# A change to a kernel

A Trainium2 kernel in Tile. Each change is traced through the code before it is run; then its result is given, and at the end why.

## The inputs

From the reference program:

~~~python
D_MODEL = 1024
BATCH = 1
SEQ = 1024
DEPTH = 1
GRID_W = 64
CTX_LEN = 256
D_MIX = D_MODEL
N_GROUPS = 4
D_GROUP = D_MIX // N_GROUPS
CONV_WIDTH = 31
FNET_HEADS = 4
FNET_HEAD_DIM = D_GROUP // FNET_HEADS
NA_HEADS = 4
NA_HEAD_DIM = D_GROUP // NA_HEADS
NA_WIN_ROWS = 8
NA_WIN_COLS = 16
NA_QBLOCK_COLS = 16
NA_KBLOCK_COLS = NA_QBLOCK_COLS + NA_WIN_COLS
SSM_GROUP_CH = 16
SSM_GROUPS = D_GROUP // SSM_GROUP_CH
SSM_STATE = 64
D_FF = 4 * D_MODEL
EPS = 1e-6
COLS_CONV = 2 * D_GROUP
COLS_FNET = D_GROUP
COLS_NA = 3 * D_GROUP
COLS_SSM = D_GROUP
IN_COLS = COLS_CONV + COLS_FNET + COLS_NA + COLS_SSM
kernel_name = "hybrid_parallel_group_dit_block"
_first_inputs = setup_inputs
_narrow_inputs = setup_inputs
~~~

The reference program's inputs, by name, type and shape:

~~~text
x: float32 [1, 1024, 1024]
c: float32 [1, 1024]
ctx: float32 [1, 256, 1024]
c_ctx: float32 [1024]
w_mod: float32 [1, 1024, 6144]
b_mod: float32 [1, 6144]
g_norm_mix: float32 [1, 1024]
w_in: float32 [1, 1024, 1792]
conv_w_dw: float32 [1, 31, 256]
conv_b_dw: float32 [1, 256]
conv_ln_g: float32 [1, 256]
conv_ln_b: float32 [1, 256]
conv_w_pw: float32 [1, 256, 256]
conv_b_pw: float32 [1, 256]
fnet_w: float32 [1, 256, 256]
fnet_b: float32 [1, 256]
na_rpb: float32 [1, 4, 15, 31]
ssm_a_re: float32 [1, 2, 16, 64]
ssm_a_im: float32 [1, 2, 16, 64]
ssm_log_dt: float32 [1, 2, 16]
ssm_b_re: float32 [1, 2, 16, 64, 16]
ssm_b_im: float32 [1, 2, 16, 64, 16]
ssm_c_re: float32 [1, 2, 16, 16, 64]
ssm_c_im: float32 [1, 2, 16, 16, 64]
ssm_d: float32 [1, 256]
ssm_w_glu: float32 [1, 256, 512]
ssm_b_glu: float32 [1, 512]
g_group: float32 [1, 1024]
w_out: float32 [1, 1024, 1024]
b_out: float32 [1, 1024]
g_norm_mlp: float32 [1, 1024]
w_ff1: float32 [1, 1024, 4096]
b_ff1: float32 [1, 4096]
w_ff2: float32 [1, 4096, 1024]
b_ff2: float32 [1, 1024]
g_final: float32 [1024]
~~~

## The kernel

This version passes the check below. Parts that the changes do not touch are left out, as marked.

~~~python
from contextlib import ExitStack
import numpy as np
import concourse.bass as bass
import concourse.tile as tile
from concourse import mybir
F32 = mybir.dt.float32
F32R = mybir.dt.float32r
I32 = mybir.dt.int32
AF = mybir.ActivationFunctionType
ALU = mybir.AluOpType
AX = mybir.AxisListType
PSUM = bass.MemoryType.PSUM
DRAM = bass.MemoryType.DRAM
P = 128
T = 1024
H = 512
TC = 256
EPS = 1e-6
MAGIC = 12582912.0
TWO_PI = 6.2831845
PI_ = 3.14159225
NQ = 190
COLS = {}
# ... lines 24 to 30 left out
NCOLS = _n
CST = {}
# ... lines 33 to 37 left out
NCST = _n
def ap(t, off, pat):
    return bass.AP(tensor=t.tensor, offset=t.offset + off, ap=[list(p) for p in pat])
def body(tc, A, out, dbg=None):
    nc = tc.nc
    V, S, G, PE, SP = nc.vector, nc.scalar, nc.gpsimd, nc.tensor, nc.sync
    dbg = dbg or {}
    NG, NS, NM, NF, NA = False, False, True, False, True
    es = ExitStack()
    def open_pool(name, side=None, space=None, stack=None):
        kw = dict(name=name, bufs=1)
        if space is not None:
            kw["space"] = space
        if side is not None:
            kw["side"] = side
        if space is not DRAM:
            kw["reuse_waits"] = "tile"
        return (stack or es).enter_context(tc.tile_pool(**kw))
    def tap(name, src):
        if name in dbg:
            SP.dma_start(dbg[name], src)
# ... lines 59 to 61 left out
    wts = open_pool("wts", "left", stack=low)
    gv = open_pool("gv", "left", stack=low)
# ... lines 64 to 66 left out
    cur = {}
    def psum_phase(**tags):
        if cur:
            cur["stack"].close()
        cur["stack"] = ExitStack()
        cur["pool"] = open_pool("psum", space=PSUM, stack=cur["stack"])
        cur["tags"] = tags
    def ps_tile(tag, name, n=512):
        return cur["pool"].tile([P, n], F32, name=name, tag=tag, bufs=cur["tags"][tag])
    def mm_tile(name="mm"):
        return ps_tile("mm", name)
    def at_tile(name="at"):
        return ps_tile("at", name)
    psum_phase(mm=2, at=4, gv=1, gn=1)
    cols = const.tile([P, NCOLS], F32, name="cols")
    SP.dma_start(cols, A["cols"])
    ident = const.tile([P, P], F32, name="ident")
    SP.dma_start(ident, A["cst"][:, 0:P])
    cst = clow.tile([P, NCST - P], F32, name="cst")
    SP.dma_start(cst, A["cst"][:, P:])
    def C(name, i=0, n=1):
        o, w = COLS[name]
        return cols[:, o + i:o + i + n]
    def K(name):
        o, w = CST[name]
        return cst[:, o - P:o - P + w]
    inv256 = clow.tile([P, P], F32, name="inv256")
    V.memset(inv256, 1.0 / 256)
    invc = const.tile([P, 2], F32, name="invc")
    V.memset(invc[:, 0:1], 1.0 / 1024)
    V.memset(invc[:, 1:2], 1.0 / 256)
    epsc = const.tile([P, 1], F32, name="epsc")
    V.memset(epsc, EPS)
    mod = const.tile([P, 6, 8, 2], F32, name="mod")
    gsc = const.tile([P, 8, 2], F32, name="gsc")
    gsc2 = const.tile([P, 8], F32, name="gsc2")
    gb2 = const.tile([P, 8], F32, name="gb2")
    sT = clow.tile([P, 8, 32], F32, name="sT")
    V.memset(sT, 0.0)
    cc = C("cc", 0, 16)
    cth = const.tile([P, 16], F32, name="cth")
    S.activation(cth, cc, AF.Tanh, scale=0.5)
    V.scalar_tensor_tensor(sT[:, :, 0:2], cth.rearrange("p (k v) -> p k v", v=2), 1.0,
                           cc.rearrange("p (k v) -> p k v", v=2), ALU.add, ALU.mult)
    def gemv(pool, wm, n, place, pt=None):
        pg = (pt or at_tile)("pg")
        for k in range(8):
            q = k % 4
            PE.matmul(pg[32 * q:32 * q + 32, :n], sT[:, k, :], wm(k), start=k < 4, stop=k >= 4,
                      skip_group_check=True)
        rows = pool.tile([P, n], F32, name="gv_rows", tag="gv_rows", bufs=2)
        S.copy(rows, pg[:, :n])
        pc = (pt or at_tile)("pc")
        for b in range(n // P):
            PE.matmul(pc[:, 2 * b:2 * b + 2], rows[:, b * P:(b + 1) * P], K("sel"), start=True, stop=True)
        for b in range(n // P):
            place(b, pc[:, 2 * b:2 * b + 2])
    def set_mod(t, k, src):
        V.tensor_scalar(mod[:, t, k, :src.shape[-1]], src, 0.5, C("b_mod", t * 8 + k), ALU.mult, ALU.add)
    def rsqrt(pool, src, n, scale=1.0):
        rt = lambda name, dt=F32: pool.tile([P, 4], dt, name=name, tag=name, bufs=2)[:, :n]
# ... lines 128 to 139 left out
    def rstd_col(pool, pt, acc, n, wi, newton=True):
        nb = n // P
        pa = pt("pa")
        for b in range(nb):
            PE.matmul(pa[:, b:b + 1], acc[:, b * P:(b + 1) * P], invc[:, wi:wi + 1], start=True, stop=True)
        if not newton:
            sd = pool.tile([P, 4], F32, name="sd", tag="sd", bufs=2)
            S.activation(sd[:, :nb], pa[:, :nb], AF.Sqrt, bias=epsc)
            rc = pool.tile([P, 4], F32, name="rc", tag="rc", bufs=2)
            V.reciprocal(rc[:, :nb], sd[:, :nb])
            return rc
        return rsqrt(pool, pa[:, :nb], nb)
    def rstd_row(pt, rc, n):
        pb = pt("pb")
        for b in range(n // P):
            PE.matmul(pb[:, b * P:(b + 1) * P], rc[:, b:b + 1].to_broadcast([P, P]), ident, start=True, stop=True)
        return pb
    def rstd_bc(pool, acc, n, wi, pt, newton=True):
        return rstd_row(pt, rstd_col(pool, pt, acc, n, wi, newton), n)
    def sumsq(pool, xs, n, eng=V):
        acc = pool.tile([P, n], F32, name="acc", tag="sqa", bufs=2)
        for k in range(8):
            if k == 0:
                S.activation(acc, xs[k], AF.Square)
            else:
                sq = pool.tile([P, n], F32, name="sq", tag="nt", bufs=3)
                S.activation(sq, xs[k], AF.Square)
                eng.tensor_tensor(acc, acc, sq, ALU.add)
        return acc
    def normchunk(pool, x, n, g, sh, pb, name, tag, hpool):
        t = pool.tile([P, n], F32, name="nt", tag="nt", bufs=3)
        V.scalar_tensor_tensor(t, x, g, pb[:, :n], ALU.mult, ALU.mult)
        nb = 32 if tag == "h" else 16
        hi = hpool.tile([P, n], F32R, name=name + "h", tag=tag, bufs=nb)
        S.activation(hi, t, AF.Identity, bias=sh)
        lo = hpool.tile([P, n], F32R, name=name + "l", tag=tag, bufs=nb)
        V.scalar_tensor_tensor(lo, t, sh, hi.bitcast(F32), ALU.add, ALU.subtract)
        return hi, lo
    def modnorm(pool, acc, xs, n, gcol, scol, name, tag, hpool, order=range(8)):
        pb = rstd_bc(pool, acc, n, 0, at_tile, NM)
        hl_ = {k: normchunk(pool, xs[k], n, gcol(k), scol(k), pb, name, tag, hpool) for k in order}
        return [hl_[k][0] for k in range(8)], [hl_[k][1] for k in range(8)]
    def load_w(src, lo_eng=None, name="w"):
        raw = wts.tile([P, 8, P], F32, name="wraw", tag="wraw", bufs=3)
        SP.dma_start(raw, src)
        hi = wts.tile([P, 8, P], F32R, name="whi", tag="whi", bufs=3)
        S.activation(hi, raw, AF.Copy)
        lo = wts.tile([P, 8, P], F32R, name="wlo", tag="wlo", bufs=3)
        (lo_eng or G).tensor_tensor(lo, raw, hi.bitcast(F32), ALU.subtract)
        return hi, lo
    def mm3(o, pairs):
        n = len(pairs)
        for i, (sh, sl, mh, ml) in enumerate(pairs):
            PE.matmul(o, sh, mh, start=i == 0, stop=False)
            PE.matmul(o, sh, ml, start=False, stop=False)
            PE.matmul(o, sl, mh, start=False, stop=i == n - 1)
    def split(dst_hi, dst_lo, src, lo_eng=None):
        S.activation(dst_hi, src, AF.Copy)
        (lo_eng or G).tensor_tensor(dst_lo, src, dst_hi.bitcast(F32), ALU.subtract)
    def group_norm_d(pool, g, src, dst):
        sq = [pool.tile([P, H], F32, name="gsq", tag="gsq", bufs=2) for _ in range(2)]
        for m in range(2):
            S.activation(sq[m], src[m], AF.Square)
        V.tensor_tensor(sq[0], sq[0], sq[1], ALU.add)
        rs = rstd_bc(pool, sq[0], H, 1, lambda name: ps_tile("gn", name), NG)
        for m in range(2):
            V.scalar_tensor_tensor(src[m], src[m], C("g_group", 2 * g + m), rs, ALU.mult, ALU.mult)
            SP.dma_start(dst[m], src[m])
    qk_d = dram.tile([512, T], F32, name="qk_d")
    kc_d = dram.tile([256, TC], F32, name="kc_d")
    v_d = dram.tile([T, 256], F32, name="v_d")
    vc_d = dram.tile([TC, 256], F32, name="vc_d")
    u_d = dram.tile([2, P, T], F32, name="u_d")
    us_d = dram.tile([256, 8, 160], F32, name="us_d")
    kb = dram.tile([16, 16, 15, 16], F32, name="kb")
    ys_d = dram.tile([256, 8, P], F32, name="ys_d")
    yg_d = dram.tile([2, 2, P, T], F32, name="yg_d")
    st = ExitStack()
    p1 = open_pool("p1", "left", stack=st)
    xt = []
    def load_x(hf):
        x = [p1.tile([P, 2, H], F32, name="x", tag="x", bufs=8) for _ in range(4)]
        for q in range(4):
            SP.dma_start(x[q], A["xT"][:, 2 * q:2 * q + 2, hf * H:(hf + 1) * H])
        xt.append([x[k // 2][:, k % 2, :] for k in range(8)])
    hh, hl = [[], []], [[], []]
    def norm_x(hf, pb, k):
        a_, b_ = normchunk(p1, xt[hf][k], H, gsc[:, k, 0:1], mod[:, 0, k, 0:1], pb, "x", "h", hp)
        hh[hf].append(a_)
        hl[hf].append(b_)
    pbs = []
    for hf in range(2):
        load_x(hf)
        pbs.append(rstd_bc(p1, sumsq(p1, xt[hf], H, (V, G)[hf]), H, 0, at_tile, NS))
    FIRST = (12, 13, 8)
    cw = {}
    def load_wm(k):
        r = [p1.tile([P, 4, 256], F32, name="wm", tag="wm", bufs=3),
             wts.tile([P, 4, 256], F32, name="wm", tag="wraw", bufs=3)]
        for q in range(2):
            SP.dma_start(r[q], A["wmodA"][k][:, 4 * q:4 * q + 4, :])
        return lambda k_: r[k_ // 4][:, k_ % 4, :]
    for k in range(8):
        gemv(p1, load_wm(k), 256, lambda b, src, k=k: set_mod(b, k, src))
        V.tensor_scalar(gsc[:, k, :], mod[:, 1, k, :], 1.0, C("g_mix", k), ALU.add, ALU.mult)
        if k < 3:
            cw[FIRST[k]] = load_w(A["w_in"][FIRST[k]], V)
        for hf in range(2):
            norm_x(hf, pbs[hf], k)
    st.close()
    cts = ExitStack()
    xp = open_pool("ctxp", "left", stack=cts)
    mod_state = [0, None]
    MODS = 16
    gvp = ps_tile("gv", "gvp")
    def mods(n):
        for _ in range(n):
            i, rows = mod_state
            if i < MODS:
                wm = wts.tile([P, 8, P], F32, name="wmB", tag="wraw", bufs=3)
                SP.dma_start(wm, A["wmodB"][i])
                pg = gvp[:, i % 2 * P:i % 2 * P + P]
                for k in range(8):
                    q = k % 4
                    PE.matmul(pg[32 * q:32 * q + 32, :], sT[:, k, :], wm[:, k, :], start=k < 4, stop=k >= 4,
                              skip_group_check=True)
            if rows is not None:
                t, k = divmod(i - 1, 8)
                c0 = 2 * P + 2 * (i - 1)
                PE.matmul(gvp[:, c0:c0 + 2], rows, K("sel"), start=True, stop=True, skip_group_check=True)
                if k == 7:
                    V.scalar_tensor_tensor(mod[:, 2 + t], gvp[:, c0 - 14:c0 + 2].rearrange("p (k v) -> p k v", v=2), 0.5,
                                           C("b_mod", (2 + t) * 8, 8)[:, :, None].to_broadcast([P, 8, 2]),
                                           ALU.mult, ALU.add)
            mod_state[1] = None
            if i < MODS:
                mod_state[0], mod_state[1] = i + 1, gv.tile([P, P], F32, name="gv_rows", tag="gv_rows", bufs=2)
                S.copy(mod_state[1], pg)
    def x_steps(w, hf, done, tag="mm"):
        o = ps_tile(tag, "mm")
        for k in range(8):
            for i, (a_, b_) in enumerate(((w[0], hh), (w[0], hl), (w[1], hh))):
                PE.matmul(o, a_[:, k, :], b_[hf][k], start=k == 0 and i == 0, stop=k == 7 and i == 2)
                yield
        done(o)
    def x_tile(w, hf, tag="mm"):
        r = []
        for _ in x_steps(w, hf, r.append, tag):
            pass
        return r[0]
    def e2_tile(name):
        return xp.tile([P, H], F32, name=name, tag="e2", bufs=4)
    def ev_ssm(m, hf, o):
        t = e2_tile("pS").rearrange("p (j c) -> p j c", j=8)
        S.copy(t[:, ::-1, :], o.rearrange("p (c j) -> p j c", j=8))
        S.dma_start(us_d[m * P:(m + 1) * P, :, 32 + hf * 64:96 + hf * 64], t)
    def ev_k(ti, hf, o):
        t = e2_tile("kt")
        S.copy(t, o)
        S.dma_start(qk_d[(ti - 6) * P:(ti - 5) * P, hf * H:(hf + 1) * H], t)
    def ev_q(ti, hf, o):
        t = qt_[ti][:, hf * H:(hf + 1) * H]
        S.copy(t.rearrange("p (j r c) -> p j r c", j=4, c=16), o.rearrange("p (r j c) -> p j r c", j=4, c=16))
        S.dma_start(qk_d[(ti - 6) * P:(ti - 5) * P, hf * H:(hf + 1) * H], t)
    def ev_u(ti, hf, o):
        t = e2_tile("ut")
        S.copy(t, o)
        S.dma_start(u_d[ti - 4, :, hf * H:(hf + 1) * H], t)
    ctt = []
    for k in range(8):
        ctt.append(xp.tile([P, TC], F32, name="ctt", tag="hc", bufs=16))
        SP.dma_start(ctt[k], A["ctxT"][:, k, :])
    for hf in range(2):
        for ti in FIRST:
            o = x_tile(cw[ti], hf, "gn" if ti == 8 else "mm")
            if ti >= 12:
                ev_ssm(ti - 12, hf, o)
            else:
                ev_k(ti, hf, o)
            if hf == 1:
                mods(2)
    ch, cl = modnorm(xp, sumsq(xp, ctt, TC), ctt, TC,
                     lambda k: gsc[:, k, 1:2], lambda k: mod[:, 0, k, 1:2], "c", "hc", xp)
    def c_tile(w):
        o = mm_tile()
        mm3(o[:, :TC], [(w[0][:, k, :], w[1][:, k, :], ch[k], cl[k]) for k in range(8)])
        return o
    for m in range(2):
        o = c_tile(cw[12 + m])
        pC = xp.tile([P, 8, 32], F32, name="pC", tag="pC", bufs=1)
        S.copy(pC[:, ::-1, :], o[:, :TC].rearrange("p (c j) -> p j c", j=8))
        S.dma_start(us_d[m * P:(m + 1) * P, :, 0:32], pC)
    def k_ctx(ti):
        o = c_tile(cw[ti])
        kc = xp.tile([P, TC], F32, name="kc", tag="pC", bufs=1)
        S.copy(kc, o[:, :TC])
        S.dma_start(kc_d[(ti - 8) * P:(ti - 7) * P, :], kc)
# ... lines 337 to 341 left out
    def tn(name, pool=None):
        return (pool or tp).tile([P, 16], F32, name="t_" + name)
    E_ = G
# ... lines 345 to 347 left out
    def expparts(x, pre):
# ... lines 349 to 358 left out
        ni = tp.tile([P, 16], I32, name="t_" + pre + "i")
# ... lines 360 to 362 left out
    def tt(o, a, b, op, eng=None):
        (eng or E_).tensor_tensor(o, a, b, op)
        return o
    are, aim = C("are", 0, 16), C("aim", 0, 16)
# ... lines 367 to 375 left out
    def frac(x):
        E_.tensor_scalar(kk, x, MAGIC, MAGIC, ALU.add, ALU.subtract)
        tt(x, x, kk, ALU.subtract)
# ... lines 379 to 385 left out
    S.activation(sn, tau, AF.Sin, scale=TWO_PI)
    S.activation(s2, tau, AF.Sin, scale=PI_)
    tt(cm, s2, s2, ALU.mult)
    E_.tensor_scalar(cm, cm, -2.0, 1.0, ALU.mult, ALU.mult)
    pw_r = tp.tile([P, 10, 16], F32, name="pw_r")
    pw_i = tp.tile([P, 10, 16], F32, name="pw_i")
# ... lines 392 to 412 left out
    def cmul(orr, oi, ar_, ai_, br_, bi_, shape, tg, eng, neg_i=False):
        def tmp_():
            if shape is None:
                return sp.tile([P, 2, 160], F32, name="cm", tag="ss", bufs=4).rearrange(
                    "p a b -> p (a b)")[:, :256].rearrange("p (a b) -> p a b", a=16)
            return tp.tile(shape, F32, name="cm", tag=tg, bufs=2)
# ... lines 419 to 428 left out
    def powstep(lo, n, base):
        bc = lambda t: t[:, base, None, :].to_broadcast([P, n, 16])
        cmul(pw_r[:, lo:lo + n, :], pw_i[:, lo:lo + n, :], bc(pw_r), bc(pw_i),
             pw_r[:, lo - base:lo - base + n, :], pw_i[:, lo - base:lo - base + n, :], [P, n, 16], f"pt{n}", E_)
# ... lines 433 to 436 left out
    pa_r = sp.tile([P, 10, 16], F32, name="pa_r")
    pa_i = sp.tile([P, 10, 16], F32, name="pa_i")
    pb_r = sp.tile([P, 8, 16], F32, name="pb_r")
    pb_i = sp.tile([P, 8, 16], F32, name="pb_i")
    for dst, src in ((pa_r, pw_r), (pa_i, pw_i)):
        V.tensor_copy(dst[0:64], src[0:64])
        V.tensor_copy(dst[64:128], src[64:128, ::-1, :])
    for dst, src in ((pb_r, pw_r), (pb_i, pw_i)):
# ... lines 445 to 455 left out
    bn = [sp.tile([P, 2, 160], F32, name="bn", tag="ss", bufs=4).rearrange("p a b -> p (a b)")[:, :256]
          for _ in range(2)]
    cn = sp.tile([P, 2, 256], F32, name="cn")
# ... lines 459 to 463 left out
    bb_r = sp.tile([P, 16, 16], F32, name="bb_r")
    bb_i = sp.tile([P, 16, 16], F32, name="bb_i")
    cmul(bb_r, bb_i, bc16(zr), bc16(zi), b3(bn[0]), b3(bn[1]), None, "ss", G)
    tst.close()
    bm = sp.tile([P, 2, 16, 32], F32, name="bm")
# ... lines 469 to 471 left out
    GB = 2
    NB_ = 16 // GB
# ... lines 474 to 476 left out
    def tmp(name, w, tag):
        return sp2.tile([P, GB, w], F32, name=name, tag=tag, bufs=2)
    def tms(name, w):
        return sp.tile([P, GB, w], F32, name=name, tag="ss", bufs=4)
    cx_ = sp.tile([P, 2, GB, 240], F32, name="cx_")
    G.memset(cx_, 0.0)
    def ssm_setup(b):
# ... lines 484 to 495 left out
        ca = sp.tile([P, 2, GB, 160], F32, name="ca", tag="ca", bufs=3)
# ... lines 497 to 505 left out
        pk = at_tile("pk")
        fw, bw = slice(0, 64), slice(64, 128)
        S.copy(cx_[fw, :, :, 112:240], ca[fw, :, :, 0:128])
        S.copy(cx_[bw, :, :, 0:128], ca[bw, :, :, 32:160])
        for g in range(GB):
            for i in range(2):
                PE.matmul(pk[32 * g:32 * g + 32, 0:240], bm[:, i, g0 + g, :], cx_[:, i, g, :],
                          start=i == 0, stop=i == 1, skip_group_check=True)
        kt_ = sp.tile([32 * GB, 240], F32, name="kt_", tag="kt_", bufs=2)
        S.copy(kt_, pk[:32 * GB, :240])
        V.scalar_tensor_tensor(kt_[:, 112:128], K("idk")[:32 * GB], C("ssm_d", b)[:32 * GB],
                               kt_[:, 112:128], ALU.mult, ALU.add)
        tz = sp.tile([P, GB, P], F32, name="tz", tag="tz", bufs=3)
# ... lines 519 to 522 left out
        wt = sp.tile([P, GB, 2, P], F32, name="wt", tag="wt", bufs=3)
        pt = at_tile("pt")
        for g in range(GB):
            for i in range(2):
                PE.transpose(pt[:, (2 * g + i) * P:(2 * g + i + 1) * P], wn[i][:, g, :], ident)
        S.copy(wt.rearrange("p a b c -> p (a b c)"), pt[:, :2 * GB * P])
        return ca, tz, wt
    def ssm_tables(b):
        g0 = GB * b
        ph, p2 = [sp2.tile([P, GB, NQ], F32, name=n, tag=n, bufs=1) for n in ("ph", "p2")]
# ... lines 533 to 541 left out
        snt = sp2.tile([P, GB, NQ], F32, name="snt", tag="sn", bufs=2)
        cst_ = sp2.tile([P, GB, NQ], F32, name="cst_", tag="cs_", bufs=2)
        S.activation(fl(snt), fl(ph), AF.Sin, scale=-TWO_PI)
        S.activation(fl(p2), fl(ph), AF.Sin, scale=PI_)
# ... lines 546 to 548 left out
    def ssm_main(b, ca, tz, wt, snt, cst_):
        g0 = GB * b
        U = sp2.tile([P, GB, 192], F32, name="U", tag="U", bufs=2)
# ... lines 552 to 554 left out
        Ss = sp2.tile([P, 2, GB, NQ], F32, name="Ss", tag="Ss", bufs=2)
# ... lines 556 to 570 left out
        for i, src in ((0, r1), (1, r3)):
# ... lines 572 to 576 left out
        xs = slice(31, 159)
# ... lines 578 to 584 left out
        py = at_tile("py")
# ... lines 586 to 602 left out
    cw[9] = load_w(A["w_in"][9])
    for hf in range(2):
# ... lines 605 to 607 left out
    for ti in (4, 5):
        w = load_w(A["w_in"][ti])
        for hf in range(2):
# ... lines 611 to 616 left out
    for tb in range(10):
# ... lines 618 to 628 left out
        vt = xp.tile([P, 256], F32, name="vt", tag="vt", bufs=1)
# ... lines 630 to 639 left out
    for m in range(2):
        v = cp.tile([P, T + 30], F32, name=f"cv{m}")
# ... lines 642 to 644 left out
    wdw = cp.tile([P, 62], F32, name="wdw")
    V.tensor_scalar(wdw, C("w_dw", 0, 62), 0.5, None, ALU.mult)
    def conv_in(m):
        w = load_w(A["w_in"][2 + m])
        gth = [cp.tile([P, H], F32, name="cth", tag="csq", bufs=2) for _ in range(2)]
        for hf in range(2):
            S.activation(gth[hf], x_tile(w, hf), AF.Tanh, scale=0.5)
        w = load_w(A["w_in"][m])
        for hf in range(2):
            V.scalar_tensor_tensor(vs[m][:, 15 + hf * H:15 + (hf + 1) * H], gth[hf], 1.0, x_tile(w, hf),
                                   ALU.add, ALU.mult)
# ... lines 656 to 659 left out
    q4 = lambda name, dt=F32: sh.tile([P, T], dt, name=name, tag="q4", bufs=9)
# ... lines 661 to 667 left out
    bg = gp.tile([P, 4], F32, name="bg")
    V.tensor_scalar(bg, C("b_glu", 0, 4), 0.5, None, ALU.mult)
    yv = ap(ys_d, 0, [[T, P], [P * T, 2], [1, T]])
    for hf in range(2):
        sl = slice(hf * H, (hf + 1) * H)
        ysb = h2(q4("ysb"))
        SP.dma_start(ysb, yv[:, :, sl])
# ... lines 675 to 677 left out
        for m in range(2):
            og, oa = at_tile("og"), at_tile("oa")
            for o, c in ((og, 2 + m), (oa, m)):
                cs_ = slice(c * P, (c + 1) * P)
                mm3(o, [(gh[:, k, cs_], glo[:, k, cs_], yh[:, k], yl[:, k]) for k in range(2)])
            th = gp.tile([P, H], F32, name="gth", tag="gth", bufs=4)
            S.activation(th, og, AF.Tanh, scale=0.5, bias=bg[:, 2 + m:3 + m])
            a1 = gp.tile([P, H], F32, name="ga", tag="gsq", bufs=2)
            S.activation(a1, oa, AF.Identity, scale=0.5, bias=bg[:, m:m + 1])
            V.scalar_tensor_tensor(th, th, 1.0, a1, ALU.add, ALU.mult)
            ths.append(th)
# ... lines 689 to 694 left out
    fwr = gp.tile([P, 2, 256], F32, name="fwr", tag="gsq", bufs=2)
    SP.dma_start(fwr, A["w_fnet"])
    fwh = gp.tile([P, 2, 256], F32R, name="fwh")
    fwl = gp.tile([P, 2, 256], F32R, name="fwl")
# ... lines 699 to 718 left out
    pz5 = at_tile("pz5")
    for m in range(2):
        PE.matmul(pz5[0:1, m * P:(m + 1) * P], ut[m][:, H:H + 1], K("bdc"), start=True, stop=True)
    S.copy(z5, pz5[0:1, :256])
    Z = []
    for par in range(2):
        z = q4("Z").rearrange("p (q t c) -> p q t c", q=2, t=2)
        for q in range(2):
            pz = at_tile("pz")
            ts_ = slice(256 * q + par, 256 * q + 256, 2)
            for m in range(2):
                for i, (u, t) in enumerate(((ue, K("bdc")), (uo, K("bds")))):
                    PE.matmul(pz[:, i * 256 + m * P:i * 256 + (m + 1) * P], u[m][:, ts_], t, start=True, stop=True)
            S.copy(z[:, q].rearrange("p a b -> p (a b)"), pz)
        Z.append(z)
    fh, fl_, ws = [], [], []
    for m in range(2):
        ms = slice(m * P, (m + 1) * P)
        pp, pq = at_tile("pp"), at_tile("pq")
        for par in range(2):
            o = pp[:, 256 * par:256 * par + 256]
            for q in range(2):
                PE.matmul(o, Z[par][:, q, 0, ms], dft[0][:, 2 * par + q, :], start=q == 0, stop=par == 1 and q == 1,
# ... lines 742 to 744 left out
        for par in range(2):
            o = pq[:, 256 * par:256 * par + 255 + par]
            for q in range(2):
                PE.matmul(o, Z[par][:, q, 1, ms], dft[1][:, 2 * par + q, 0:255 + par], start=q == 0, stop=q == 1,
# ... lines 749 to 755 left out
        pp, pq = ws[m]
        ws[m] = w = q4("ab")
        S.copy(w[:, 0:H], pp)
        S.copy(w[:, H:T], pq)
    for m in range(2):
        w = ws[m]
        a_, b_ = gp.tile([P, H], F32, name="fa", tag="gsq", bufs=2), gp.tile([P, H], F32, name="fb", tag="gsq", bufs=2)
# ... lines 763 to 780 left out
    for hf in range(2):
        sl = slice(hf * H, (hf + 1) * H)
        yf = q4("yf").rearrange("p (m c) -> p m c", m=2)
        for m in range(2):
            ms = slice(m * P, (m + 1) * P)
            o = at_tile("fo")
            mm3(o, [(fwh[:, k, ms], fwl[:, k, ms], fh[k][:, sl], fl_[k][:, sl]) for k in range(2)])
            S.activation(yf[:, m, :], o, AF.Identity, bias=C("b_fnet", m))
        if "y_f0" in dbg:
# ... lines 790 to 795 left out
    for ti in (6, 7):
        qt_[ti] = q4("qt")
        w = load_w(A["w_in"][ti])
        for hf in range(2):
# ... lines 800 to 802 left out
    vcx = ka.tile([P, 2, 256], F32, name="vcx")
    SP.dma_start(vcx, ap(vc_d, 0, [[256, P], [P * 256, 2], [1, 256]]))
    bts = []
    for jc in range(3):
        bts.append(ka.tile([P, 1024], F32, name=f"bt{jc}"))
        G.memset(bts[jc][:, 384:640], 0.0)
    JC, C0 = (0, 1, 1, 2), (0, 8, 24, 32)
    NU = 32
    heads, windows, state = {}, {}, {}
    unit = lambda n: (n // 16, n // 4 % 4, n % 4)
    def prep_bias(q):
        if q < 8:
            rh, hd = q // 4, q % 4
            windows[q] = ka.tile([P, 12, 48], F32, name="wt_", tag="wt_", bufs=2)
            SP.dma_start(windows[q], A["rpb"][hd, :, 4 - 4 * rh:16 - 4 * rh, :])
# ... lines 818 to 827 left out
        S.activation(qs, qr, AF.Copy, scale=-0.125)
        V.scalar_tensor_tensor(qs[64:128], qr[64:128], -0.125, qs[64:128].bitcast(F32), ALU.mult, ALU.subtract)
        heads[q] = kh, kl, qs
    def prep_values(p, j):
        rh, pr = divmod(p, 2)
        vw = ka.tile([P, 3, P], F32, name="vw", tag="vw", bufs=4)
        for r in range(4):
            SP.dma_start(vw[32 * r:32 * r + 32],
                         ap(v_d, (rh * 256 + r * 64 + C0[j]) * 256 + pr * P, [[256, 32], [4 * 64 * 256, 3], [1, P]]))
        state["vw", p, j] = vw
    def bias(n):
        rh, hd, j = unit(n)
        jc, side = JC[j], hd % 2
        t = bts[jc][:, 640 * side:640 * side + 384].rearrange("p (r c) -> p r c", c=32)
        b0 = (16, 8, 0)[jc]
        G.tensor_tensor(t, K("colm")[:, None, jc * 32:(jc + 1) * 32].to_broadcast([P, 12, 32]),
                        windows[n // 4][:, :, b0:b0 + 32], ALU.subtract)
        G.tensor_tensor(t, t, K("rowm")[:, rh * 12:rh * 12 + 12, None].to_broadcast([P, 12, 32]), ALU.add)
# ... lines 846 to 856 left out
    NP_TAPS = 9
    accs = [None, None]
    def tap_steps(m, hf):
        if hf == 0:
            accs[m] = cp.tile([P, T], F32, name="cacc", tag="c4", bufs=2)
        o_ = hf * H
        acc = accs[m][:, o_:o_ + H]
        w = lambda k: wdw[:, m * 31 + k:m * 31 + k + 1]
        x = lambda k: vs[m][:, o_ + k:o_ + k + H]
        pacc = cp.tile([P, H], F32, name="pacc", tag="csq", bufs=2)
        S.activation(pacc, x(0), AF.Copy, scale=w(0))
        V.tensor_scalar(acc, x(NP_TAPS), w(NP_TAPS), C("b_dw", m), ALU.mult, ALU.add)
        done = 1
        for n, k in enumerate(range(NP_TAPS + 1, 31)):
            if done < NP_TAPS and done * (30 - NP_TAPS) <= n * NP_TAPS:
                t = cp.tile([P, H], F32, name="ptmp", tag="csq", bufs=2)
# ... lines 873 to 881 left out
    for hf in range(2):
# ... lines 883 to 888 left out
    gl.close()
    psum_phase(S=2, T=1, mm=1, ch=1)
    mp = open_pool("mix", "left", stack=cs)
    csq = lambda name, dt=F32: mp.tile([P, H], dt, name=name, tag="lsq", bufs=5)
    X = [[None] * 8, [None] * 8]
    gt1 = lambda k: mod[:, 2, k, 0:1]
    gt2 = lambda k: mod[:, 5, k, 0:1]
    gb1 = const.tile([P, 8], F32, name="gb1")
    V.tensor_tensor(gb1, mod[:, 2, :, 0], C("b_out", 0, 8), ALU.mult)
    def load_res(hf):
        for q in range(4):
            x = resp[hf].tile([P, 2, H], F32, name="X", tag="X", bufs=4)
            SP.dma_start(x, A["xT"][:, 2 * q:2 * q + 2, hf * H:(hf + 1) * H])
            for i in range(2):
                k = 2 * q + i
                X[hf][k] = x[:, i, :]
                V.tensor_scalar(X[hf][k], X[hf][k], gb1[:, k:k + 1], None, ALU.add)
    gt_ = {}
    def g_tiles(g, hf, m):
        gt_[g, hf, m] = [gt_p.tile([P, H], F32R, name=n_, tag="g", bufs=16) for n_ in ("gh", "gl")]
        return gt_[g, hf, m]
    def g_load(g, hf, ms=(0, 1)):
        for m in ms:
            hi, lo = g_tiles(g, hf, m)
            raw = csq("graw")
            if g == 1:
                SP.dma_start(raw, yg_d[0, m, :, hf * H:(hf + 1) * H])
                split(hi, lo, raw, V)
            else:
                raw = raw.rearrange("p (i c) -> p i c", i=8)
                SP.dma_start(raw, yg_d[1, m].rearrange("p (i c) -> p i c", i=8)[:, :, 64 * hf:64 * hf + 64])
                perm = lambda t: t.rearrange("p (c i) -> p i c", i=8)
                split(perm(hi), perm(lo), raw, V)
# ... lines 922 to 935 left out
    def ch_tile(name):
        return ps_tile("ch", name)
    def rstd_steps(pool, sqs, out):
        rc = rstd_col(pool, ch_tile, sqs[0], H, 1, NA)
        yield
        out.append(rstd_row(ch_tile, rc, H))
    lnc = mp.tile([P, 4], F32, name="lnc")
    pwh = mp.tile([P, 2, 256], F32R, name="pwh")
    pwl = mp.tile([P, 2, 256], F32R, name="pwl")
    def ln_setup():
        V.tensor_scalar(lnc[:, 0:2], C("ln_g", 0, 2), 0.5, None, ALU.mult)
        V.tensor_scalar(lnc[:, 2:4], C("ln_b", 0, 2), 0.5, None, ALU.mult)
        pwr = csq("pwr").rearrange("p (k c) -> p k c", k=2)
        SP.dma_start(pwr, A["w_pw"])
        V.tensor_scalar(pwr, pwr, 0.5, None, ALU.mult)
        split(pwh, pwl, pwr)
# ... lines 952 to 1001 left out
    yna = [apool.tile([P, 4, 256], F32, name=f"yna{rh}") for rh in range(2)]
    ssq = apool.tile([P, 2, 4], F32, name="ssq")
    pT = ps_tile("T", "p_t", 1024)
    def na_steps(rh):
        y = yna[rh]
        for j in range(4):
            t = apool.tile([P, 640], F32, name="nsq", tag="ptt", bufs=2)
# ... lines 1009 to 1014 left out
        for m in range(2):
# ... lines 1016 to 1021 left out
            t = apool.tile([P, 640], F32, name="ntk", tag="ptt", bufs=2)[:, :H]
# ... lines 1023 to 1025 left out
    def scores(n):
        rh, hd, j = unit(n)
        kh, kl, qs = heads[n // 4]
        jc, c0, side = JC[j], C0[j], hd % 2
        if j == 0:
            state["st", n // 4] = apool.tile([P, 12], F32, name="st_", tag="st_", bufs=3)
# ... lines 1032 to 1034 left out
        s_ = ps_tile("S", "p_s", 1024)[:, 128 + side * 128:768 + side * 128]
# ... lines 1036 to 1043 left out
        pr_ = apool.tile([P, 640], F32, name="pr_", tag="pr_", bufs=2)
        V.tensor_tensor_reduce(pr_, s_, bts[jc][:, 384 * side:384 * side + 640], scale=1.0, scalar=1e30, op0=ALU.add,
                               op1=ALU.min, accum_out=st_[:, j:j + 1])
        S.activation(pr_, pr_, AF.Exp, scale=-1.0, bias=st_[:, j:j + 1], accum_out=st_[:, 4 + j:5 + j])
# ... lines 1048 to 1054 left out
    def transposes(n):
        pr_ = state["p", n]
        for i in range(5):
            PE.transpose(pT[:, i * P:(i + 1) * P], pr_[:, i * P:(i + 1) * P], ident)
        ptt = apool.tile([P, 640], F32, name="ptt", tag="ptt", bufs=2)
        S.copy(ptt, pT[:, :640])
        state["t", n] = ptt
# ... lines 1062 to 1077 left out
    def bulk_steps():
        yield from w_steps(3, 0)
        yield from w_steps(1, 0)
        yield from w_steps(0, 0)
        yield from w_steps(2, 0)
    def taps():
        for hf in range(2):
            yield from tap_steps(1, hf)
    def mod_steps():
        for i in range(mod_state[0], 32, 2):
            wm = []
            for q in range(2):
                wm.append(wts.tile([P, 8, P], F32, name="wmB", tag="wraw", bufs=3))
                SP.dma_start(wm[q], A["wmodB"][i + q])
            yield
            pg = ch_tile("pg")
            rows = []
            for q in range(2):
# ... lines 1096 to 1099 left out
                rows.append(gv.tile([P, P], F32, name="gv_rows", tag="gv_rows", bufs=2))
                S.copy(rows[q], pg[:, q * P:(q + 1) * P])
            yield
            pc = ch_tile("pc")
# ... lines 1104 to 1109 left out
    GL = {19: (3, 1, (0,)), 21: (3, 1, (1,)), 23: (1, 1, (0,)), 25: (1, 1, (1,))}
# ... lines 1111 to 1114 left out
    TAPS = 9
# ... lines 1116 to 1122 left out
    FILL, START = 6, 4
    def fill(n, it=bulk):
        for _ in range(n):
            next(it, None)
# ... lines 1127 to 1157 left out
    psum_phase(mm=3, at=5)
# ... lines 1159 to 1167 left out
    def mid_norm(hf, pool, tag):
        nh[hf], nl[hf] = mods_of(hf, pool, tag)
        for k in range(8):
            S.activation(X[hf][k], X[hf][k], AF.Identity, bias=gb2[:, k:k + 1])
    ORDER = (6, 7, 2, 3, 0, 1, 4, 5)
    def w_part(o, w, cs_, first, last):
        for c in cs_:
            hi, lo = gt_[c // 2, 1, c % 2]
            PE.matmul(o, w[0][:, c, :], hi, start=first and c == cs_[0], stop=False)
            PE.matmul(o, w[0][:, c, :], lo, start=False, stop=False)
            PE.matmul(o, w[1][:, c, :], hi, start=False, stop=last and c == cs_[-1])
    def w_close(k, o):
        V.scalar_tensor_tensor(X[1][k], o, gt1(k), X[1][k], ALU.mult, ALU.add)
    held = []
# ... lines 1182 to 1189 left out
    for k in range(3, 8):
        w = load_w(A["w_outk"][k])
        o = mm_tile()
        w_part(o, w, ORDER, True, True)
        w_close(k, o)
    mid_norm(0, hm0, "hm")
    mid_norm(1, gt_p, "g")
    tap("xm0", X[0][0])
    NU2 = 16
    def w_split(a, b=None, op=None):
        if b is not None:
            v = wf.tile([P, 4, P], F32, name="ws", tag="ws", bufs=1)
            G.tensor_tensor(v, a, b, op)
            a = v
        hi = wf.tile([P, 4, P], F32R, name="w2h", tag="w2h", bufs=4)
        lo = wf.tile([P, 4, P], F32R, name="w2l", tag="w2l", bufs=4)
        S.activation(hi, a, AF.Copy)
        G.tensor_tensor(lo, a, hi.bitcast(F32), ALU.subtract)
        return hi, lo
    def w1_load(f):
        r = []
        for i in range(2):
            r.append(wf.tile([P, 4, P], F32, name="w1r", tag="w1r", bufs=5))
            SP.dma_start(r[i], A["w_ff1"][f, :, 4 * i:4 * i + 4])
        return r
    def w2_load(u, p):
        t = wf.tile([P, 4, P], F32, name="w2r", tag="w2r", bufs=2)
        SP.dma_start(t, A["w_ff2"][u, p])
        return w_split(t)
    def prod(o, w, b, start=True):
        for k in range(4):
            for i, (a_, m_) in enumerate(((w[0], b[k][0]), (w[0], b[k][1]), (w[1], b[k][0]))):
                PE.matmul(o, a_[:, k, :], m_, start=start and k == 0 and i == 0, stop=k == 3 and i == 2,
                          skip_group_check=True)
    def f_tile():
        return fin.tile([P, H], F32, name="ft", tag="ft", bufs=4)
    def activate(t, f, src=None):
        S.activation(t, t if src is None else src, AF.Relu, bias=C("b_ff1", f))
        S.activation(t, t, AF.Square)
        hi = fin.tile([P, H], F32R, name="fh", tag="fh", bufs=4)
        lo = fin.tile([P, H], F32R, name="fl", tag="fl", bufs=4)
        S.activation(hi, t, AF.Copy)
        V.tensor_tensor(lo, t, hi.bitcast(F32), ALU.subtract)
        return hi, lo
    def ff2(k, hf, w, hid):
        o = mm_tile("f2")
        mm3(o, [(w[0][:, 2 * (k % 2) + f, :], w[1][:, 2 * (k % 2) + f, :], *hid[f, hf]) for f in range(2)])
        x = X[hf][k]
        V.scalar_tensor_tensor(x, o, gt2(k), x, ALU.mult, ALU.add)
    B = lambda hf, k0: [(nh[hf][k], nl[hf][k]) for k in range(k0, k0 + 4)]
    b11, b21, b12, b22 = B(0, 0), B(0, 4), B(1, 0), B(1, 4)
    def combine(a, b, op, eng, pool, tag, n, bank=False):
        r = []
        for k in range(4):
            (ah, al), (bh, bl) = [[t.bitcast(F32) for t in x[k]] for x in (a, b)]
            v = at_tile("cv") if bank else comb.tile([P, H], F32, name="cv", tag="cv", bufs=2)
# ... lines 1246 to 1248 left out
            hi, lo = [pool.tile([P, H], F32R, name="cb", tag=tag, bufs=n) for _ in range(2)]
# ... lines 1250 to 1253 left out
    units, raws = {0: {}, 1: {}}, {}
    def first(u, f, raw, halves):
        w = [w_split(x) for x in raw]
        for hf in halves:
            o = mm_tile()
            for i in range(2):
                prod(o, w[i], ((b11, b21), (b12, b22))[hf][i], start=i == 0)
            units[u][f, hf] = activate(f_tile(), 2 * u + f, o)
    def w1_first(u):
        if u < NU2:
            raws[u] = [w1_load(2 * u + 1)]
    def w1_second(u):
        if u < NU2:
            raws[u].append(w1_load(2 * u))
# ... lines 1268 to 1280 left out
        units[u] = t1, t2, t3, t4, m1
    def tail(u):
        (a21, a22), (a11, a12) = raws.pop(u)
        t1, t2, t3, t4, m1 = units[u]
        hid = {}
        w1_first(u + 1)
        m5 = at_tile("m5")
        prod(m5, w_split(a11, a12, ALU.add), b22)
        V.tensor_tensor(t3, m5, t3, ALU.add)
        hid[0, 1] = activate(t3, 2 * u)
        V.tensor_tensor(t1, t1, m5, ALU.subtract)
        m4 = at_tile("m4")
        prod(m4, w_split(a22), c4)
        V.tensor_tensor(t2, m4, t2, ALU.add)
        hid[1, 0] = activate(t2, 2 * u + 1)
        prod(m1, w_split(a21, a11, ALU.subtract), c6, start=False)
        V.tensor_tensor(t4, m1, t4, ALU.add)
        hid[1, 1] = activate(t4, 2 * u + 1)
        prod(m4, w_split(a12, a22, ALU.subtract), c7, start=False)
        V.tensor_tensor(t1, m4, t1, ALU.add)
        hid[0, 0] = activate(t1, 2 * u)
        w1_second(u + 1)
        units[u] = hid
    def second(u, halves=(1, 0)):
        for p in range(4):
            w = w2_load(u, p)
            for k in (2 * p, 2 * p + 1):
                for hf in halves:
                    ff2(k, hf, w, units[u])
    with tc.manual_schedule(engines={mybir.EngineType.PE}):
# ... lines 1311 to 1328 left out
        w1_second(2)
        for u in range(2, NU2):
            head(u)
            second(u - 1)
            tail(u)
    comb_s.close()
    last = open_pool("last", "left")
    def final(hf):
        pb = rstd_bc(last, acc[hf], H, 0, at_tile, NF)
        for k in range(8):
            x = X[hf][k]
            V.scalar_tensor_tensor(x, x, C("g_final", k), pb, ALU.mult, ALU.mult)
            SP.dma_start(out[:, k, hf * H:(hf + 1) * H], x)
    acc = [last.tile([P, H], F32, name="acc", tag="sqa", bufs=2) for hf in range(2)]
    ws = [w2_load(NU2 - 1, p) for p in range(4)]
    for hf in (1, 0):
        for k in range(8):
            ff2(k, hf, ws[k // 2], units[NU2 - 1])
            x = X[hf][k]
            if k == 0:
                S.activation(acc[hf], x, AF.Square)
            else:
                sq = last.tile([P, H], F32, name="sq", tag="nt", bufs=3)
                S.activation(sq, x, AF.Square)
                V.tensor_tensor(acc[hf], acc[hf], sq, ALU.add)
        final(hf)
    cur["stack"].close()
    es.close()
def _colv(v):
    return np.ascontiguousarray(v.reshape(-1, P).T)
def ssm_d(d):
    o = np.zeros((2, 2, 32, 8), np.float32)
    o[:, :, :16] = d.reshape(8, 2, 16).transpose(1, 2, 0)
    return o.reshape(P, 8)
def prep(inp):
    a = {k: np.asarray(v) for k, v in inp.items()}
    A = {}
# ... lines 1366 to 1368 left out
    wm = a["w_mod"][0].reshape(8, P, 6, 8, P)
# ... lines 1370 to 1402 left out
    A = {k: np.ascontiguousarray(v, dtype=np.float32) for k, v in A.items()}
# ... lines 1404 to 1445 left out
def kernel(**inputs):
    import concourse.bacc as bacc
    from concourse.bass_utils import run_bass_kernel_spmd
    A = prep(inputs)
    nc = bacc.Bacc("TRN2", target_bir_lowering=False, num_devices=1)
    aps = {k: nc.dram_tensor("in_" + k, v.shape, F32, kind="ExternalInput").ap() for k, v in A.items()}
    out = nc.dram_tensor("out_0", (P, 8, T), F32, kind="ExternalOutput").ap()
    with tile.TileContext(nc, schedule_with_timeline_sim=True) as tc:
        body(tc, aps, out)
    r = run_bass_kernel_spmd(nc, [{"in_" + k: v for k, v in A.items()}], core_ids=[0])
    o = np.asarray(r.results[0]["out_0"])
    return np.ascontiguousarray(o.transpose(2, 1, 0).reshape(1, T, 1024))
~~~

## The check

Each version is built for the chip and then run in the instruction-level simulator with its race detector on. The run must end, and the outputs must be finite and agree with the reference within bounds. A version can fail by a data race, a semaphore race, a deadlock, NaN or inf, wrong values, a read of memory that it has not written, or a refusal by the build. The simulator fills memory that was never written with NaN and refuses most reads of bytes that still belong to an earlier tile. Tile gives a tile its slot at its first write; tiles of one tag take their slots in the order in which the code first writes them, while other ready work may be reordered; a deadlock over slots is found when the kernel is built.

## Change 1, to the kernel above

~~~diff
--- before.py
+++ after.py
@@ -42,6 +42,7 @@
     nc = tc.nc
     V, S, G, PE, SP = nc.vector, nc.scalar, nc.gpsimd, nc.tensor, nc.sync
     dbg = dbg or {}
+    X1 = 2
     NG, NS, NM, NF, NA = False, False, True, False, True
     es = ExitStack()
     def open_pool(name, side=None, space=None, stack=None):
@@ -77,7 +78,9 @@
         return ps_tile("mm", name)
     def at_tile(name="at"):
         return ps_tile("at", name)
-    psum_phase(mm=2, at=4, gv=1, gn=1)
+    def st_tile(name="st"):
+        return ps_tile("st", name)
+    psum_phase(mm=2, at=2, st=2, gv=1, gn=1)
     cols = const.tile([P, NCOLS], F32, name="cols")
     SP.dma_start(cols, A["cols"])
     ident = const.tile([P, P], F32, name="ident")
@@ -109,14 +112,14 @@
     V.scalar_tensor_tensor(sT[:, :, 0:2], cth.rearrange("p (k v) -> p k v", v=2), 1.0,
                            cc.rearrange("p (k v) -> p k v", v=2), ALU.add, ALU.mult)
     def gemv(pool, wm, n, place, pt=None):
-        pg = (pt or at_tile)("pg")
+        pg = (pt or st_tile)("pg")
         for k in range(8):
             q = k % 4
             PE.matmul(pg[32 * q:32 * q + 32, :n], sT[:, k, :], wm(k), start=k < 4, stop=k >= 4,
                       skip_group_check=True)
         rows = pool.tile([P, n], F32, name="gv_rows", tag="gv_rows", bufs=2)
         S.copy(rows, pg[:, :n])
-        pc = (pt or at_tile)("pc")
+        pc = (pt or st_tile)("pc")
         for b in range(n // P):
             PE.matmul(pc[:, 2 * b:2 * b + 2], rows[:, b * P:(b + 1) * P], K("sel"), start=True, stop=True)
         for b in range(n // P):
@@ -175,8 +178,8 @@
         lo = hpool.tile([P, n], F32R, name=name + "l", tag=tag, bufs=nb)
         V.scalar_tensor_tensor(lo, t, sh, hi.bitcast(F32), ALU.add, ALU.subtract)
         return hi, lo
-    def modnorm(pool, acc, xs, n, gcol, scol, name, tag, hpool, order=range(8)):
-        pb = rstd_bc(pool, acc, n, 0, at_tile, NM)
+    def modnorm(pool, acc, xs, n, gcol, scol, name, tag, hpool, order=range(8), pt=None):
+        pb = rstd_bc(pool, acc, n, 0, pt or at_tile, NM)
         hl_ = {k: normchunk(pool, xs[k], n, gcol(k), scol(k), pb, name, tag, hpool) for k in order}
         return [hl_[k][0] for k in range(8)], [hl_[k][1] for k in range(8)]
     def load_w(src, lo_eng=None, name="w"):
@@ -227,10 +230,6 @@
         a_, b_ = normchunk(p1, xt[hf][k], H, gsc[:, k, 0:1], mod[:, 0, k, 0:1], pb, "x", "h", hp)
         hh[hf].append(a_)
         hl[hf].append(b_)
-    pbs = []
-    for hf in range(2):
-        load_x(hf)
-        pbs.append(rstd_bc(p1, sumsq(p1, xt[hf], H, (V, G)[hf]), H, 0, at_tile, NS))
     FIRST = (12, 13, 8)
     cw = {}
     def load_wm(k):
@@ -239,19 +238,33 @@
         for q in range(2):
             SP.dma_start(r[q], A["wmodA"][k][:, 4 * q:4 * q + 4, :])
         return lambda k_: r[k_ // 4][:, k_ % 4, :]
+    pbs = []
+    def add_rstd(hf):
+        pb = rstd_bc(p1, sumsq(p1, xt[hf], H, (V, G)[hf]), H, 0, st_tile, NS)
+        pbs.append(p1.tile([P, H], F32, name="rb", tag="rb", bufs=2))
+        S.copy(pbs[hf], pb)
     for k in range(8):
-        gemv(p1, load_wm(k), 256, lambda b, src, k=k: set_mod(b, k, src))
+        wm = load_wm(k)
+        if k == 0:
+            load_x(0)
+            add_rstd(0)
+        gemv(p1, wm, 256, lambda b, src, k=k: set_mod(b, k, src))
         V.tensor_scalar(gsc[:, k, :], mod[:, 1, k, :], 1.0, C("g_mix", k), ALU.add, ALU.mult)
         if k < 3:
             cw[FIRST[k]] = load_w(A["w_in"][FIRST[k]], V)
-        for hf in range(2):
-            norm_x(hf, pbs[hf], k)
+        norm_x(0, pbs[0], k)
+        if k == X1:
+            load_x(1)
+            add_rstd(1)
+            for k_ in range(k):
+                norm_x(1, pbs[1], k_)
+        if k >= X1:
+            norm_x(1, pbs[1], k)
     st.close()
     cts = ExitStack()
     xp = open_pool("ctxp", "left", stack=cts)
     mod_state = [0, None]
     MODS = 16
-    gvp = ps_tile("gv", "gvp")
     def mods(n):
         for _ in range(n):
             i, rows = mod_state
@@ -311,15 +324,15 @@
         SP.dma_start(ctt[k], A["ctxT"][:, k, :])
     for hf in range(2):
         for ti in FIRST:
-            o = x_tile(cw[ti], hf, "gn" if ti == 8 else "mm")
+            o = x_tile(cw[ti], hf, (("mm", "gn"), ("at", "gv"))[hf][ti == 8])
             if ti >= 12:
                 ev_ssm(ti - 12, hf, o)
             else:
                 ev_k(ti, hf, o)
-            if hf == 1:
-                mods(2)
+    gvp = ps_tile("gv", "gvp")
+    mods(6)
     ch, cl = modnorm(xp, sumsq(xp, ctt, TC), ctt, TC,
-                     lambda k: gsc[:, k, 1:2], lambda k: mod[:, 0, k, 1:2], "c", "hc", xp)
+                     lambda k: gsc[:, k, 1:2], lambda k: mod[:, 0, k, 1:2], "c", "hc", xp, pt=st_tile)
     def c_tile(w):
         o = mm_tile()
         mm3(o[:, :TC], [(w[0][:, k, :], w[1][:, k, :], ch[k], cl[k]) for k in range(8)])
@@ -503,7 +516,7 @@
         G.tensor_tensor(v4(ca[:, 1]), pax(pa_r), cx(1), ALU.mult)
         G.tensor_tensor(v4(t2), pax(pa_i), cx(0), ALU.mult)
         V.scalar_tensor_tensor(ca[:, 1], ca[:, 1], -1.0, t2, ALU.mult, ALU.subtract)
-        pk = at_tile("pk")
+        pk = st_tile("pk")
         fw, bw = slice(0, 64), slice(64, 128)
         S.copy(cx_[fw, :, :, 112:240], ca[fw, :, :, 0:128])
         S.copy(cx_[bw, :, :, 0:128], ca[bw, :, :, 32:160])
@@ -521,7 +534,7 @@
             SP.dma_start(ap(kb, o_, [[3840, 16], [1, 240]]), kt_[32 * g:32 * g + 16, :])
             SP.dma_start(tz[:, g, :], ap(kb, o_, [[16, 8], [3840, 16], [1, 128]]))
         wt = sp.tile([P, GB, 2, P], F32, name="wt", tag="wt", bufs=3)
-        pt = at_tile("pt")
+        pt = st_tile("pt")
         for g in range(GB):
             for i in range(2):
                 PE.transpose(pt[:, (2 * g + i) * P:(2 * g + i + 1) * P], wn[i][:, g, :], ident)
@@ -676,7 +689,7 @@
         split(yh, yl, ysb, V)
         ths = []
         for m in range(2):
-            og, oa = at_tile("og"), at_tile("oa")
+            og, oa = st_tile("og"), at_tile("oa")
             for o, c in ((og, 2 + m), (oa, m)):
                 cs_ = slice(c * P, (c + 1) * P)
                 mm3(o, [(gh[:, k, cs_], glo[:, k, cs_], yh[:, k], yl[:, k]) for k in range(2)])
@@ -716,7 +729,7 @@
         V.memset(uo[m][:, 0:1], 0.0)
         V.tensor_tensor(ue[m][:, 1:H], ut[m][:, 1:H], ut[m][:, T - 1:H:-1], ALU.add)
         G.tensor_tensor(uo[m][:, 1:H], ut[m][:, 1:H], ut[m][:, T - 1:H:-1], ALU.subtract)
-    pz5 = at_tile("pz5")
+    pz5 = st_tile("pz5")
     for m in range(2):
         PE.matmul(pz5[0:1, m * P:(m + 1) * P], ut[m][:, H:H + 1], K("bdc"), start=True, stop=True)
     S.copy(z5, pz5[0:1, :256])
@@ -724,7 +737,7 @@
     for par in range(2):
         z = q4("Z").rearrange("p (q t c) -> p q t c", q=2, t=2)
         for q in range(2):
-            pz = at_tile("pz")
+            pz = (at_tile, st_tile)[q]("pz")
             ts_ = slice(256 * q + par, 256 * q + 256, 2)
             for m in range(2):
                 for i, (u, t) in enumerate(((ue, K("bdc")), (uo, K("bds")))):
@@ -734,7 +747,7 @@
     fh, fl_, ws = [], [], []
     for m in range(2):
         ms = slice(m * P, (m + 1) * P)
-        pp, pq = at_tile("pp"), at_tile("pq")
+        pp, pq = at_tile("pp"), st_tile("pq")
         for par in range(2):
             o = pp[:, 256 * par:256 * par + 256]
             for q in range(2):
@@ -783,7 +796,7 @@
         yf = q4("yf").rearrange("p (m c) -> p m c", m=2)
         for m in range(2):
             ms = slice(m * P, (m + 1) * P)
-            o = at_tile("fo")
+            o = (at_tile, st_tile)[m]("fo")
             mm3(o, [(fwh[:, k, ms], fwl[:, k, ms], fh[k][:, sl], fl_[k][:, sl]) for k in range(2)])
             S.activation(yf[:, m, :], o, AF.Identity, bias=C("b_fnet", m))
         if "y_f0" in dbg:
@@ -891,6 +904,7 @@
     mp = open_pool("mix", "left", stack=cs)
     csq = lambda name, dt=F32: mp.tile([P, H], dt, name=name, tag="lsq", bufs=5)
     X = [[None] * 8, [None] * 8]
+    pairs_ = [[], []]
     gt1 = lambda k: mod[:, 2, k, 0:1]
     gt2 = lambda k: mod[:, 5, k, 0:1]
     gb1 = const.tile([P, 8], F32, name="gb1")
@@ -898,6 +912,7 @@
     def load_res(hf):
         for q in range(4):
             x = resp[hf].tile([P, 2, H], F32, name="X", tag="X", bufs=4)
+            pairs_[hf].append(x)
             SP.dma_start(x, A["xT"][:, 2 * q:2 * q + 2, hf * H:(hf + 1) * H])
             for i in range(2):
                 k = 2 * q + i
@@ -1196,6 +1211,8 @@
     mid_norm(1, gt_p, "g")
     tap("xm0", X[0][0])
     NU2 = 16
+    ON_V = ((0, 1, 3, 4, 6, 7), (2, 5))
+    SEGS = ((1, 0, 512), (0, 0, 256), (0, 256, 256))
     def w_split(a, b=None, op=None):
         if b is not None:
             v = wf.tile([P, 4, P], F32, name="ws", tag="ws", bufs=1)
@@ -1231,10 +1248,11 @@
         S.activation(hi, t, AF.Copy)
         V.tensor_tensor(lo, t, hi.bitcast(F32), ALU.subtract)
         return hi, lo
-    def ff2(k, hf, w, hid):
-        o = mm_tile("f2")
-        mm3(o, [(w[0][:, 2 * (k % 2) + f, :], w[1][:, 2 * (k % 2) + f, :], *hid[f, hf]) for f in range(2)])
-        x = X[hf][k]
+    def ff2(k, hf, w, hid, c0=0, n=H):
+        o = mm_tile("f2")[:, :n]
+        cs_ = slice(c0, c0 + n)
+        mm3(o, [(w[0][:, 2 * (k % 2) + f, :], w[1][:, 2 * (k % 2) + f, :], *[t[:, cs_] for t in hid[f, hf]]) for f in range(2)])
+        x = X[hf][k][:, cs_]
         V.scalar_tensor_tensor(x, o, gt2(k), x, ALU.mult, ALU.add)
     B = lambda hf, k0: [(nh[hf][k], nl[hf][k]) for k in range(k0, k0 + 4)]
     b11, b21, b12, b22 = B(0, 0), B(0, 4), B(1, 0), B(1, 4)
@@ -1333,25 +1351,36 @@
             tail(u)
     comb_s.close()
     last = open_pool("last", "left")
-    def final(hf):
-        pb = rstd_bc(last, acc[hf], H, 0, at_tile, NF)
+    def final(hf, c0, n, acc):
+        pb = rstd_bc(last, acc, n, 0, at_tile, NF)
+        rb = last.tile([P, H], F32, name="rb", tag="rb", bufs=2)[:, :n]
+        S.copy(rb, pb[:, :n])
         for k in range(8):
-            x = X[hf][k]
-            V.scalar_tensor_tensor(x, x, C("g_final", k), pb, ALU.mult, ALU.mult)
-            SP.dma_start(out[:, k, hf * H:(hf + 1) * H], x)
-    acc = [last.tile([P, H], F32, name="acc", tag="sqa", bufs=2) for hf in range(2)]
+            x = X[hf][k][:, c0:c0 + n]
+            if k in ON_V[c0 + n < H or hf == 1]:
+                V.scalar_tensor_tensor(x, x, C("g_final", k), pb[:, :n], ALU.mult, ALU.mult)
+            else:
+                S.activation(x, x, AF.Copy, scale=C("g_final", k))
+                G.tensor_tensor(x, x, rb, ALU.mult)
+            if k % 2:
+                SP.dma_start(out[:, k - 1:k + 1, hf * H + c0:hf * H + c0 + n], pairs_[hf][k // 2][:, :, c0:c0 + n])
     ws = [w2_load(NU2 - 1, p) for p in range(4)]
-    for hf in (1, 0):
+    todo = []
+    for hf, c0, n in SEGS:
+        acc = last.tile([P, H], F32, name="acc", tag="sqa", bufs=2)[:, :n]
         for k in range(8):
-            ff2(k, hf, ws[k // 2], units[NU2 - 1])
-            x = X[hf][k]
+            ff2(k, hf, ws[k // 2], units[NU2 - 1], c0, n)
+            x = X[hf][k][:, c0:c0 + n]
             if k == 0:
-                S.activation(acc[hf], x, AF.Square)
+                S.activation(acc, x, AF.Square)
             else:
-                sq = last.tile([P, H], F32, name="sq", tag="nt", bufs=3)
+                sq = last.tile([P, H], F32, name="sq", tag="nt", bufs=3)[:, :n]
                 S.activation(sq, x, AF.Square)
-                V.tensor_tensor(acc[hf], acc[hf], sq, ALU.add)
-        final(hf)
+                V.tensor_tensor(acc, acc, sq, ALU.add)
+        if todo:
+            final(*todo.pop())
+        todo.append((hf, c0, n, acc))
+    final(*todo.pop())
     cur["stack"].close()
     es.close()
 def _colv(v):
~~~

### Trace

1. Hunks in order.
 - `X1 = 2`, a constant.
 - `st_tile`; first PSUM phase becomes mm=2, at=2, st=2, gv=1, gn=1.
 - `gemv`: `pg` and `pc` move to tag st.
 - `modnorm` gains `pt`.
 - The old `pbs` loop goes. `add_rstd` puts `pa` and `pb` in st and copies `pb` to SBUF `rb` (p1, 2 slots of 2 KiB). Half 1 starts at k=2.
 - `gvp` is created later; hf=1 x tiles use tags at and gv; `mods(6)` replaces three `mods(2)`; the context norm uses st.
 - `pk`, `pt`, `og`, `pz5`, `pz` (q=1), `pq`, `fo` (m=1) move to st.
 - `pairs_` keeps the `[P, 2, H]` residual tiles.
 - `ON_V`, `SEGS`; `ff2` takes `c0, n`.
 - The tail works in three segments, with S/G work in `final`, an `rb` copy, and paired output DMAs.

2. PSUM total. 2+2+2+1+1 = 8 banks of `[P, 512]` F32, 2 KiB each. The Trainium skill's PSUM page gives 8 banks per partition, so it fits exactly. Later phases are S=2 (1024 wide, 4 banks), T=1 (2 banks), mm=1, ch=1 = 8, and mm=3, at=5 = 8.

3. Is `st_tile` called in a phase with no st tag, giving a KeyError? `gemv` appears at the start only. `ssm_setup`, GLU and fnet stand before `psum_phase(S=2, ...)`. They used tag at, which the second phase lacks too, so no printed call falls there. `final` passes `at_tile`; the `pt=st_tile` argument is at the context call only. No printed call misses its tag.

4. st slots in the opening loop, k=0. `pa` takes slot 0 and is read by the Sqrt activation. `pb` takes slot 1 and is read by `S.copy(pbs[hf], pb)`. `pg` then needs slot 0, whose readers precede it; `pc` needs slot 1, whose reader is the copy. At k=2: `pg`, `pc`, then `pa`, `pb` of half 1, each after the earlier pair's last reader in code. At k=7 only `pg`, `pc`. No tile waits on a later reader, so there is no cycle here.

5. Are `hh[1]` and `hl[1]` in index order? At k=0 and 1 only half 0 is normalised. At k=2 the inner loop appends k_=0, 1, then `if k >= X1` appends 2; then 3 to 7. Eight entries in order. Their `gsc[:, k_, 0:1]` and `mod[:, 0, k_, 0:1]` were written in trips 0 and 1. Tag h gets 2 halves × 8 × 2 = 32 first writes with bufs=32, so none waits. Tag x: 4+4 in 8 slots. `pbs[1]` is appended before its first use.

6. `rb` bytes: `rstd_row` fills columns 0..511 for n=512 and the copy moves all 512, so `pb[:, :n]` reads written bytes. p1 grows by 2 × 2 KiB. Its visible tags are x 32, wm 12, sqa 4, nt 6, gv_rows 2, rb 4 KiB, about 60; h needs 64 and wts 36. Around 161 KiB plus constants whose widths are left out; the total cannot be formed, though about 208 KiB is usable.

7. wraw order. `load_wm(0)` moves ahead of the x loads; each trip still takes one wraw for `wm` and, for k<3, one for `load_w`, each read in its own trip. Three slots suffice.

8. Tag gv, one slot. `x_tile(cw[8], 1, "gv")` writes it and `ev_k` copies it out. `gvp = ps_tile("gv", "gvp")` follows in code and is first written in `mods(6)`, after that release. Is the closure name bound? Every printed `mods` call is after the assignment. Is the previous count kept? Three times 2 equals 6, so `mod_state[0]` is again 6. Within `mods(6)`: i=0 writes columns 0–127; i=1 writes 128–255, then the sel product goes to column 256; i=2 reuses 0–127, whose reader `S.copy` was issued before. A `start` from the sel product clears the bank's bits only after the eight products of pg i are all issued on PE in program order, so no open sum is cut.

9. Tag gn: hf=0, ti=8 uses it and `ev_k` frees it; no hf=1 tile uses it. Tag at: two hf=1 tiles, copied by `ev_ssm`. Tag mm: two at hf=0. Fine.

10. Context norm: `pa` and `pb` in st, `pb` live across eight chunks. The next st user is `pk` in `ssm_setup` or later, after those readers in code.

11. Do at=2 and st=2 hold fnet's four live tiles? `pp, pq` for m=0 and m=1 stay in `ws` until the copies: `pp` twice in at, `pq` twice in st. Exactly two each. Before them `pz5` and `pz` have been copied out. GLU holds one `og` and one `oa` per m, both read within the trip. `fo` alternates and is read at once. `pk` and `pt` are each copied out within `ssm_setup`.

12. `ssm_main` has `py = at_tile("py")` and partly omitted lines; whether it keeps three at tiles at once cannot be seen, and at went from 4 to 2. The deciding lines are left out. Setup's tiles are out of that tag, which lowers demand; no printed line shows a third.

13. `ff2` slices: `o` is `[P, n]`; each `hid[f, hf]` is a pair (hi, lo), sliced to `c0:c0+n`, giving four operands for `mm3`. `second` uses the defaults and is unchanged. Moving operands are F32R tiles of 512 columns, so 256:512 is inside. Weights `ws` hold 4 hi and 4 lo in bufs=4 and are read through all three segments, with no fifth allocation.

14. Tail by hand. Segment (1,0,512): acc0 filled, pushed. Segment (0,0,256): acc1 in sqa slot 1, eight `ff2`, then `final(1,0,512,acc0)`. Segment (0,256,256): acc2 needs slot 0; acc0's readers are the `pa` products in the final just issued. Then `final(0,0,256,acc1)`, and after the loop `final(0,256,256,acc2)`. All of (1: 0–511) and (0: 0–511) is covered once. `final` changes `x` in place only after its squares have been taken.

15. `rstd_bc` with n=256: nb=2, `pa[:, 0:2]`, `rc[:, :2]`, `pb[:, 0:256]`. The reads `pb[:, :n]` and `rb` up to n are written. `rb` has two slots; the third waits for the first final's G reads, which precede it. `pa` and `pb` take two of five at slots per final, freed by its own readers.

16. Operand rules. GpSimd gets `x` and `rb`, both SBUF; PSUM would be forbidden, and that is why `rb` exists. The `S.activation` Copy with a `[P,1]` scale is a per-partition pointer scale, which the ScalarE page allows. x·g then ·rb is the same product up to rounding. `ON_V` is indexed by a bool: True, True, False; k outside the tuple goes to S/G, so every k is scaled once.

17. Paired DMA: at k=1, `out[:, 0:2, ...]` from `pairs_[hf][0]`; at k=7, `out[:, 6:8]` from `[3]`. Shapes are `[P, 2, n]` both sides. `X[hf][k] = x[:, i, :]` is a view of the same tile, so dependencies cover both the V and the G writers. Printed updates of X are in place; no printed line rebinds it.

18. `last` grows by 4 KiB after `comb_s.close()`, which frees the combination tiles. Small.

19. Weighing: every printed slot order closes, indices cover the output, and operands are legal. The riskiest new access is the paired output DMA from `pairs_`, closed by `X[hf][k] = x[:, i, :]`; the residual doubt is the unseen at use in `ssm_main`. The forecast is that the version passes.

Verdict before the run: it passes the check (chance of passing: 85 in 100).

### Result

The version passed the check.

## Why change 1 passed

A near version deadlocked:

~~~text
DeadlockException: Deadlock detected!
Tile wm_415 (needed by I-417, InstDMACopy from kernel.py::239) is waiting for a slot of tag 'wm' (without tag= or offset=, a tile's tag is its name) of pool 'p1' (bufs=3); all of that tag's slots are held by wm_316, wm_349, wm_382.
Tile wm_416 (needed by I-418, InstDMACopy from kernel.py::239) is waiting for a slot of tag 'wraw' of pool 'wts' (bufs=3); all of that tag's slots are held by wm_317, wm_350, wm_383.
Tile pg_320 (needed by I-321, InstMatmult from kernel.py::118) is waiting for a slot of tag 'st' of pool 'psum' (bufs=2); all of that tag's slots are held by pb_153, pb_293.
[cut]
~~~

From that version to this one:

~~~diff
--- before.py
+++ after.py
@@ -240,9 +240,13 @@
         return lambda k_: r[k_ // 4][:, k_ % 4, :]
     pbs = []
+    def add_rstd(hf):
+        pb = rstd_bc(p1, sumsq(p1, xt[hf], H, (V, G)[hf]), H, 0, st_tile, NS)
+        pbs.append(p1.tile([P, H], F32, name="rb", tag="rb", bufs=2))
+        S.copy(pbs[hf], pb)
     for k in range(8):
         wm = load_wm(k)
         if k == 0:
             load_x(0)
-            pbs.append(rstd_bc(p1, sumsq(p1, xt[0], H, V), H, 0, st_tile, NS))
+            add_rstd(0)
         gemv(p1, wm, 256, lambda b, src, k=k: set_mod(b, k, src))
         V.tensor_scalar(gsc[:, k, :], mod[:, 1, k, :], 1.0, C("g_mix", k), ALU.add, ALU.mult)
@@ -252,5 +256,5 @@
         if k == X1:
             load_x(1)
-            pbs.append(rstd_bc(p1, sumsq(p1, xt[1], H, G), H, 0, st_tile, NS))
+            add_rstd(1)
             for k_ in range(k):
                 norm_x(1, pbs[1], k_)
~~~

The opening loop could most easily have broken at its st slots. `psum_phase(mm=2, at=2, st=2, gv=1, gn=1)` gives that tag two slots, and each trip's `pg` and `pc` need them. The normalising factor of a half is read by `norm_x` until k=7. In this version `S.copy(pbs[hf], pb)` moves it to the SBUF tile `rb`, so the PSUM `pb` ends at that copy and both slots serve later trips.

The near version appended the PSUM result of `rstd_bc` itself to `pbs`. After k=0 one slot was held and `pg`, `pc` and half 1's `pa` could still pass through the other. At k=2 half 1's `pb` took that one. The message shows it: `pg_320` waits for tag st, held by `pb_153` and `pb_293`. The cycle follows from the code: the next `gemv` needs a slot to produce `gsc` and `mod` for its k, while the later `norm_x` calls that must read both `pb` tiles need those values. `pg_320` is likely the k=3 tile. The waits of `wm_415` and `wm_416` follow, since the earlier weight tiles are read only by the blocked products. The rule is the build's slot rule: a slot frees after its tile's last reader.

On a chip. No chip run of this version is shown, and a pass in the simulator leaves that open.

The trace in hindsight. The forecast was right. Step 4 decided it: it ran the st slots and named the reader of `pb` as `S.copy(pbs[hf], pb)`. It did not say that without the copy both `pb` tiles would live until k=7, and step 19 ranked the paired output DMA as riskiest instead of this place. Recounted: 8 banks in each phase, 32 tiles of tag h, 60 KiB of visible p1 tags, `mods` at 6, and `ON_V` indexed True, True, False. Step 12 rested on left-out lines of `ssm_main`, step 11 partly on the left-out lines around `ws`, and step 6 could form no total. The pass settles these doubts for the build and simulator: two at slots were enough, and the space fits.

To carry over. When PSUM tiles move to a tag with fewer slots and a loop allocates from that tag, list every tile kept in a Python list across trips. Check that the kept tiles leave a slot free for the producer that their last readers depend on, or that each is copied out first.
